# A change to a kernel

A Trainium2 kernel in Tile for eight cores. Each change is traced through the code before it is run; then its result is given, and at the end why.

## The inputs

From the reference program:

~~~python
D_MODEL = 1024
BATCH = 1
SEQ = 2048
DEPTH = 1
HEAD_DIM = 64
A_HEADS = 6
A_WIDTH = A_HEADS * HEAD_DIM
DILATED_PATTERNS = ((128, 1), (512, 4), (2048, 16))
B_HEADS = 6
B_NOPE = 64
B_ROPE = 32
B_VDIM = 64
Q_RANK = 192
KV_RANK = 128
B_WIDTH = B_HEADS * B_VDIM
ROPE_THETA = 10000.0
QBLOCK = 128
C_GROUPS = 4
C_GROUP_DIM = 64
C_WIDTH = C_GROUPS * C_GROUP_DIM
CHUNK = 128
MIX_WIDTH = A_WIDTH + B_WIDTH + C_WIDTH
D_FF = 4 * D_MODEL
ALPHA = (2 * DEPTH) ** 0.25
BETA = (8 * DEPTH) ** -0.25
EPS = 1e-5
NEG_INF = -1e30
OFF_CQ = 3 * A_WIDTH
OFF_CKV = OFF_CQ + Q_RANK
OFF_KPE = OFF_CKV + KV_RANK
OFF_U = OFF_KPE + B_ROPE
OFF_V = OFF_U + C_WIDTH
P_IN = OFF_V + C_WIDTH
kernel_name = 'hybrid_dilated_mla_sgu_deepnorm_encoder'
_first_inputs = setup_float32
_narrow_inputs = setup_float32
~~~

The reference program's inputs, by name, type and shape, before any split over the cores:

~~~text
x: bfloat16 [1, 2048, 1024]
w_in: bfloat16 [1, 1024, 2016]
q_norm: bfloat16 [1, 192]
w_q_up: bfloat16 [1, 192, 576]
kv_norm: bfloat16 [1, 128]
w_kv_up: bfloat16 [1, 128, 768]
sgu_ln_g: bfloat16 [1, 256]
sgu_ln_b: bfloat16 [1, 256]
sgu_w: bfloat16 [1, 4, 128, 128]
sgu_b: bfloat16 [1, 4, 128]
mix_norm: bfloat16 [1, 1024]
w_out: bfloat16 [1, 1024, 1024]
ln1_g: bfloat16 [1, 1024]
ln1_b: bfloat16 [1, 1024]
w_ff1: bfloat16 [1, 1024, 4096]
b_ff1: bfloat16 [1, 4096]
w_ff2: bfloat16 [1, 4096, 1024]
b_ff2: bfloat16 [1, 1024]
ln2_g: bfloat16 [1, 1024]
ln2_b: bfloat16 [1, 1024]
~~~

## The kernel

This version passes the check below.

~~~python
import numpy as np
import ml_dtypes
from concourse import bass, mybir
import concourse.libnrt as libnrt
from concourse.kernels.custom_comms.operand import get_peer_info
AF = mybir.ActivationFunctionType
ALU = mybir.AluOpType
AX = mybir.AxisListType
BF = mybir.dt.bfloat16
F32 = mybir.dt.float32
ds = bass.ds
S, D, DFF = 2048, 1024, 4096
NC, TL = 8, 256
ALPHA = 2.0 ** 0.25
EPS = 1e-5
QS = 96.0 ** -0.5
SLOPES = [float(np.float32(2.0 ** (-8.0 * k / 6))) for k in range(1, 7)]
INVALID = 1e30
ONES = float(np.array([0x3F803F80], np.uint32).view(np.float32)[0])
SHIFT = 64.0
DEN_MAX = 1e33
TALL = 270.0
def input_shard_spec():
    return {"x": (None, ("core_a", "core_b", "hbm"), None)}
def _rope_table():
    inv = 10000.0 ** (-np.arange(0, 32, 2, dtype=np.float32) / np.float32(32))
    ang = np.arange(S, dtype=np.float32)[:, None] * inv[None, :].astype(np.float32)
    c, s = np.cos(ang), np.sin(ang)
    k = np.concatenate([c, c, -s, s], axis=1)
    return np.concatenate([k, k * QS], axis=1).astype(np.float32)
def _dist_table():
    out = np.full((NC, 2, 128, 832), INVALID, np.float32)
    pi = np.arange(128)
    hf, cc, mm = pi // 64, (pi % 64) // 16, pi % 16
    for c in range(NC):
        for e in range(2):
            i = 16 * mm + 4 * cc + 2 * hf + e
            kj = np.arange(384)
            off = kj[None] - 64 - i[:, None]
            kpos = TL * c - 64 + kj
            ok = (np.abs(off) <= 64) & ((kpos >= 0) & (kpos < S))[None]
            out[c, e, :, 0:384] = np.where(ok, np.abs(off), INVALID)
            l = np.arange(128)
            lq = 16 * c + mm
            off = l[None] - lq[:, None]
            for a in range(2):
                ok = (np.abs(off) <= 64) & ((cc % 2) == a)[:, None]
                out[c, e, :, 384 + 128 * a:512 + 128 * a] = np.where(ok, 16 * np.abs(off), INVALID)
            kj = np.arange(192)
            n = 4 * mm + cc
            off = kj[None] - 64 - n[:, None]
            kp = 64 * c - 64 + kj
            ok = (np.abs(off) <= 64) & ((kp >= 0) & (kp < 512))[None]
            out[c, e, :, 640:832] = np.where(ok, 4 * np.abs(off), INVALID)
    return out.astype(ml_dtypes.bfloat16)
def kernel(tc, ins, outs):
    nc = tc.nc
    G = [list(range(NC))]
    x, w_in = ins["x"][0], ins["w_in"][0]
    w_q_up, w_kv_up = ins["w_q_up"][0], ins["w_kv_up"][0]
    sgu_w, w_out = ins["sgu_w"][0], ins["w_out"][0]
    w_ff1, w_ff2 = ins["w_ff1"][0], ins["w_ff2"][0]
    out = outs[0][0]
    ident_d = nc.inline_tensor(np.eye(128).astype(ml_dtypes.bfloat16), name="ident_tab")
    rope_d = nc.inline_tensor(_rope_table(), name="rope_tab")
    dist_d = nc.inline_tensor(_dist_table(), name="dist_tab")
    qsc = np.zeros((128, 3), np.float32)
    for p in range(3):
        qsc[:64, p] = 0.125 / SLOPES[2 * p]
        qsc[64:, p] = 0.125 / SLOPES[2 * p + 1]
    qsc_d = nc.inline_tensor(qsc, name="qscale_tab")
    vall = nc.dram_tensor("v_all", [10 * TL, 384], BF)
    pid = nc.sync.partition_id()
    const = tc.alloc_tile_pool(name="const", bufs=1)
    ps = tc.alloc_tile_pool(name="ps", bufs=1, space=bass.MemoryType.PSUM)
    wk = tc.alloc_tile_pool(name="wk", bufs=2)
    mem = tc.alloc_tile_pool(name="mem", bufs=1)
    def at(off, shape, name, dt=BF, bufs=1):
        return mem.tile(list(shape), dt, name=name, tag=name, offset=off, bufs=bufs)
    def tps(shape):
        return ps.tile(list(shape), BF, name="tps", tag="tps", bufs=1)
    def one(shape=(128, 512), dt=F32):
        return ps.tile(list(shape), dt, name="one", tag="one", bufs=4)
    def acc(shape, tag):
        return ps.tile(list(shape), F32, name=tag, tag=tag, bufs=2 if tag == "acc_m" else 1)
    K = tc.keep_in_program_order
    hold = [None]
    def sdma(out, in_):
        d = K(nc.sync.dma_start(out=out, in_=in_))
        if hold[0] is not None:
            tc.add_manual_dep(d.ins, hold[0].ins.name, mybir.DependencyInfo(mybir.DependencyClass.Sync, mybir.DependencyReason.DATA), reason="issue later")
            hold[0] = None
        return d
    def adma(out, in_):
        return K(nc.scalar.dma_start(out=out, in_=in_))
    def brow(t, key, n, dma=sdma):
        dma(t, ins[key][0:1, :].to_broadcast([128, n]))
    w_in_v = w_in.rearrange("(k p) f -> p k f", p=128)
    ident = const.tile([128, 128], BF, name="ident")
    adma(ident[:], ident_d[:, :])
    x_sb = at(130816, [128, 2, D], "x_sb", BF)
    for qt in range(2):
        sdma(x_sb[:, qt, :], x[qt * 128:(qt + 1) * 128, :])
    w_c = at(97536, [128, 8, 352], "w_c", BF)
    sdma(w_c[:, 0:4, :], w_in_v[:, 0:4, 1152:1504])
    sdma(w_c[:, 4:8, :], w_in_v[:, 4:8, 1152:1504])
    rope = const.tile([128, 2, 128], F32, name="rope")
    sdma(rope[:], rope_d[ds(pid * TL, TL), :].rearrange("(j p) f -> p j f", p=128))
    gn = const.tile([128, 320], BF, name="gn")
    brow(gn[:, 192:320], "kv_norm", 128)
    brow(gn[:, 0:192], "q_norm", 192)
    wkvu = at(181760, [128, 768], "wkvu", BF)
    sdma(wkvu[:], w_kv_up)
    w_kv_in = at(167168, [128, 8, 768], "w_kv_in", BF)
    for k in range(0, 8, 4):
        sdma(w_kv_in[:, k:k + 4, :], w_in_v[:, k:k + 4, 384:1152])
    wqu = at(179456, [96, 2, 576], "wqu", BF)
    sdma(wqu[:], w_q_up.rearrange("(k p) f -> p k f", p=96))
    kT = at(0, [128, 8, 6, TL], "kT", BF)
    w_uv = at(103168, [128, 8, 512], "w_uv", BF)
    sg_g = const.tile([128, 256], BF, name="sg_g")
    sg_b = const.tile([128, 256], BF, name="sg_b")
    rows = const.tile([60, 128], BF, name="rows")
    qscale = const.tile([128, 3], F32, name="qscale")
    w_qa = at(83968, [128, 8, 384], "w_qa", BF)
    sguw = at(142336, [128, 4, 128], "sguw")
    dist = at(139008, [128, 2, 832], "dist", BF)
    kall = at(43264, [128, 10, 768], "kall", BF)
    sdma(qscale[:], qsc_d[:, :])
    def late_loads(after):
        hold[0] = after
        sdma(w_qa[:], w_in_v[:, :, 0:384])
        for r0 in (0, 9):
            sdma(vall[r0 * TL:(r0 + 1) * TL, :].rearrange("(p a) f -> p (a f)", a=2), kall[:, r0, :])
        sdma(dist[:], dist_d[ds(pid, 1)].rearrange("o e p f -> p (o e) f"))
    def sgu_loads():
        sdma(rows[0:32, :], ins["b_ff1"][0].rearrange("(a b) -> a b", b=128))
        sdma(rows[32:36, :], ins["sgu_b"][0])
        for i, key in enumerate(("mix_norm", "ln1_g", "ln1_b")):
            sdma(rows[36 + 8 * i:44 + 8 * i, :], ins[key][0].rearrange("(a b) -> a b", b=128))
        sdma(sguw[:], sgu_w.rearrange("g t s -> t g s"))
        brow(sg_g[:], "sgu_ln_g", 256, sdma)
        brow(sg_b[:], "sgu_ln_b", 256, sdma)
    qT = at(126208, [128, 6, TL], "qT", BF)
    warm = const.tile([128, 512], BF, name="warm")
    nc.vector.memset(warm[:].bitcast(F32), 0.0)
    kT_ones = kT[96:128].rearrange("p r h i -> p (r h i)").bitcast(F32)
    nc.gpsimd.memset(kT_ones[:, 0:3072], ONES)
    nc.vector.memset(kT_ones[:, 3072:6144], ONES)
    nc.vector.memset(qT[96:128].rearrange("p h i -> p (h i)").bitcast(F32), 0.0)
    for r0 in (0, 9):
        nc.vector.memset(kall[:, r0, :].bitcast(F32), 0.0)
    half = const.tile([128, 8], F32, name="half")
    nc.gpsimd.memset(half[:], -0.5)
    kT1 = const.tile([128, 1], BF, name="ones_col")
    nc.gpsimd.memset(kT1[:], 1.0)
    vb = at(24576, [128, 16, 6, 65], "vb", BF)
    v65 = at(121088, [128, 2, 6, 65], "v65")
    nc.gpsimd.memset(v65[:, :, :, 64:65], 1.0)
    wk_k = at(159232, [128, 384], "wk_k")
    nc.vector.tensor_copy(wk_k[:].rearrange("p (h d) -> p h d", h=6), wkvu[:].rearrange("p (h v d) -> p v h d", v=2, d=64)[:, 0])
    wv_v = wkvu[:].rearrange("p (h v d) -> p v h d", v=2, d=64)[:, 1]
    def rsqrt(dst, src, scale, n, eps=EPS, dve=False):
        t = wk.tile([128, 8], F32, name="rs_t", tag="rs_t", bufs=4)
        if dve:
            nc.vector.tensor_scalar(out=t[:, 0:n], in0=src, scalar1=scale, scalar2=eps, op0=ALU.mult, op1=ALU.add)
        else:
            K(nc.gpsimd.tensor_scalar(out=t[:, 0:n], in0=src, scalar1=scale, scalar2=eps, op0=ALU.mult, op1=ALU.add))
        K(nc.gpsimd.tensor_tensor(out=dst, in0=t[:, 0:n], in1=half[:, 0:n], op=ALU.pow))
    A2 = ALPHA * ALPHA
    def mm(out, lhsT, rhs, start, stop):
        K(nc.tensor.matmul(out, lhsT=lhsT, rhs=rhs, start=start, stop=stop))
    def tr_(out, in_):
        K(nc.tensor.transpose(out, in_, ident[:]))
    def keep_warm(n, tag):
        p = acc((128, 512), tag)
        for i in range(n):
            mm(p[:], warm[:, 0:128], warm[:], True, True)
    keep_warm(7, "acc_d")
    xT = at(113920, [128, 8, TL], "xT", BF)
    for qt in range(2):
        for i in range(2):
            p = one((128, 4, 128), BF)
            for k in range(4):
                tr_(p[:, k, :], x_sb[:, qt, (4 * i + k) * 128:(4 * i + k + 1) * 128])
            (nc.scalar.copy if i else nc.vector.tensor_copy)(xT[:, 4 * i:4 * i + 4, qt * 128:(qt + 1) * 128], p[:])
    cqT = at(150784, [96, 4, TL], "cqT")
    ckv_own = at(152832, [128, TL], "ckv_own")
    kown = at(118016, [96, 6, TL], "kown")
    ss = const.tile([128, 2, 2], F32, name="ss")
    rs = const.tile([128, 2, 2], F32, name="rs")
    cps, cns = [], []
    for qt in range(2):
        tok = slice(qt * 128, (qt + 1) * 128)
        p = one()
        cps.append(p)
        for k in range(8):
            mm(p[:, 0:352], xT[:, k, tok], w_c[:, k, :], k == 0, k == 7)
        junk = wk.tile([128, 384], F32, name="junk", tag="junk", bufs=1)
        nc.scalar.activation(junk[:, 0:128], p[:, 192:320], AF.Square, scale=128.0 ** -0.5, accum_out=ss[:, qt, 0:1])
        rsqrt(rs[:, qt, 0:1], ss[:, qt, 0:1], 1.0, 1)
        cn = at(153856 + qt * 1088, [128, 544], f"cn{qt}")
        cns.append(cn)
        ra = wk.tile([128, 32], F32, name="ra", tag="ra")
        rb = wk.tile([128, 32], F32, name="rb", tag="rb")
        nc.vector.tensor_mul(ra[:], p[:, 320:352], rope[:, qt, 0:32])
        nc.vector.tensor_mul(rb[:, 0:16], p[:, 336:352], rope[:, qt, 32:48])
        nc.vector.tensor_mul(rb[:, 16:32], p[:, 320:336], rope[:, qt, 48:64])
        nc.vector.tensor_add(cn[:, 320:352], ra[:], rb[:])
        nc.vector.scalar_tensor_tensor(out=cn[:, 192:320], in0=p[:, 192:320], scalar=rs[:, qt, 0:1], in1=gn[:, 192:320], op0=ALU.mult, op1=ALU.mult)
    keep_warm(4, "acc_m")
    t = tps((32, 2, 128))
    t2 = ps.tile([128, 2, 128], BF, name="acc_d", tag="acc_d", bufs=1)
    for qt in range(2):
        tr_(t[:, qt, :], cns[qt][:, 320:352])
    nc.scalar.copy(kown[64:96, 0, :], t[:].rearrange("p q t -> p (q t)"))
    for qt in range(2):
        tr_(t2[:, qt, :], cns[qt][:, 192:320])
    nc.vector.tensor_copy(ckv_own[:], t2[:].rearrange("p q t -> p (q t)"))
    keep_warm(2, "acc_m")
    nc.vector.tensor_copy(kown[64:96, 1:6, :], kown[64:96, 0:1, :].to_broadcast([32, 5, TL]))
    for pr in range(3):
        p = one((64, 2, TL)) if pr == 0 else acc((64, 2, TL), "acc_m")
        for i in range(2):
            h = 2 * pr + i
            mm(p[:, i, :], wk_k[:, h * 64:(h + 1) * 64], ckv_own[:], True, True)
        kc = (nc.vector.tensor_copy if pr == 1 else nc.scalar.copy)(kown[0:64, 2 * pr:2 * pr + 2, :], p[:])
        if pr == 1:
            hold[0] = kc
    sdma(w_uv[:], w_in_v[:, :, 1504:2016])
    for qt in range(2):
        p = one() if qt else acc((128, 512), "acc_d")
        mm(p[:, 0:384], ckv_own[:, qt * 128:(qt + 1) * 128], wv_v, True, True)
        (nc.scalar.copy if qt else nc.vector.tensor_copy)(v65[:, qt, :, 0:64], p[:, 0:384].rearrange("p (h d) -> p h d", h=6))
    for qt in range(2):
        cn, p = cns[qt], cps[qt]
        junk = wk.tile([128, 384], F32, name="junk", tag="junk", bufs=1)
        nc.scalar.activation(junk[:, 128:320], p[:, 0:192], AF.Square, scale=192.0 ** -0.5, accum_out=ss[:, qt, 1:2])
        rsqrt(rs[:, qt, 1:2], ss[:, qt, 1:2], 1.0, 1)
        cf = wk.tile([128, 192], F32, name="cf", tag="cf", bufs=1)
        nc.vector.scalar_tensor_tensor(out=cf[:], in0=p[:, 0:192], scalar=rs[:, qt, 1:2], in1=gn[:, 0:192], op0=ALU.mult, op1=ALU.mult)
        nc.vector.tensor_copy(cn[:, 0:192], cf[:])
        nc.vector.tensor_sub(cn[:, 352:544], cf[:], cn[:, 0:192])
    zs = [at(160000 + qt * 2048, [128, 512], f"z{qt}", F32) for qt in range(2)]
    def z_proj(qt):
        p = one()
        for k in range(8):
            mm(p[:], xT[:, k, qt * 128:(qt + 1) * 128], w_uv[:, k, :], k == 0, k == 7)
        nc.scalar.activation(zs[qt][:], p[:], AF.Gelu_apprx_tanh)
    qa = at(129280, [128, 3, 2, 128], "qa", BF)
    def q_a(pr):
        p = one()
        for k in range(8):
            mm(p[:, 0:TL], w_qa[:, k, pr * 128:(pr + 1) * 128], xT[:, k, :], k == 0, k == 7)
        pv = p[:, 0:TL].rearrange("p (mm cc hf e) -> p e hf cc mm", cc=4, hf=2, e=2)
        for e in range(2):
            nc.scalar.mul(qa[:, pr, e, :].rearrange("p (hf cc mm) -> p hf cc mm", hf=2, cc=4), pv[:, e], qscale[:, pr:pr + 1])
    def q_in(qt):
        t = tps((128, 4, 128))
        for i, c0 in enumerate((0, 96, 352, 448)):
            tr_(t[0:96, i, :], cns[qt][:, c0:c0 + 96])
        nc.vector.tensor_copy(cqT[:, :, qt * 128:(qt + 1) * 128], t[0:96])
    qbs = {}
    def q_up(qt):
        tok = slice(qt * 128, (qt + 1) * 128)
        bs = [one(), acc((128, 512), "acc_m" if qt else "acc_d")]
        for g in range(2):
            for k in range(4):
                mm(bs[g][:, 0:288], cqT[:, k, tok], wqu[:, k % 2, g * 288:(g + 1) * 288], k == 0, k == 3)
        qb = at(156032, [128, 2, 3, 96], "qb", bufs=2)
        ra = at(158464, [128, 2, 3, 32], "qra", F32)
        rb = at(159232, [128, 2, 3, 32], "qrb", F32)
        def tab(lo, n):
            return rope[:, qt, lo:lo + n].unsqueeze(1).to_broadcast([128, 3, n])
        for g in range(2):
            bv = bs[g][:, 0:288].rearrange("p (h d) -> p h d", h=3)
            nc.scalar.mul(qb[:, g, :, 0:64], bv[:, :, 0:64], QS)
            nc.vector.tensor_mul(ra[:, g], bv[:, :, 64:96], tab(64, 32))
            nc.vector.tensor_mul(rb[:, g, :, 0:16], bv[:, :, 80:96], tab(96, 16))
            nc.vector.tensor_mul(rb[:, g, :, 16:32], bv[:, :, 64:80], tab(112, 16))
        nc.vector.tensor_add(qb[:, :, :, 64:96], ra[:], rb[:])
        qbs[qt] = qb
    def q_out(qt):
        t = tps((96, 6, 128))
        for h in range(6):
            tr_(t[:, h, :], qbs[qt][:, h // 3, h % 3, :])
        nc.vector.tensor_copy(qT[0:96, :, qt * 128:(qt + 1) * 128], t[:])
    kT_own = at(147712, [128, 768], "kT_own", BF)
    kps = [one(), acc((128, 512), "acc_m"), acc((128, 512), "acc_d")]
    for pr in range(3):
        for k in range(8):
            mm(kps[pr][:, 0:TL], w_kv_in[:, k, pr * 128:(pr + 1) * 128], xT[:, k, :], k == 0, k == 7)
        nc.scalar.copy(kT_own[:, pr * TL:(pr + 1) * TL], kps[pr][:, 0:TL])
    q_in(0)
    q_in(1)
    v_own = at(149248, [128, 2, 384], "v_own", BF)
    for qt in range(2):
        p = one()
        for k in range(8):
            mm(p[:, 0:384], xT[:, k, qt * 128:(qt + 1) * 128], w_kv_in[:, k, 384:768], k == 0, k == 7)
        vc = nc.vector.tensor_copy(v_own[:, qt, :], p[:, 0:384])
        if qt == 0:
            q_up(0)
            q_up(1)
    q_out(0)
    q_out(1)
    late_loads(vc)
    vdst = vall[TL:9 * TL, :]
    with tc.collective(replica_groups=G, shared_outs=[kT[0:96], vb[:], kall[:, 1:9, :], vdst], sems=4) as cc:
        i0 = cc.remote_dma_broadcast_einops(kT[0:96].rearrange("p r h i -> p r (h i)"), kown[:].rearrange("p h i -> p (h i)"), remote_sem=cc.sems[0], repeat="R p f -> S p R f")
        i1 = cc.remote_dma_broadcast_einops(vb[:].rearrange("p (r j) h d -> p r (j h d)", r=8), v65[:].rearrange("p j h d -> p (j h d)"), remote_sem=cc.sems[1], repeat="R p f -> S p R f")
        i2 = cc.remote_dma_broadcast_einops(kall[:, 1:9, :], kT_own[:], remote_sem=cc.sems[2], repeat="R p f -> S p R f")
        i3 = cc.remote_dma_broadcast_einops(vdst.rearrange("(r j p) f -> r j p f", r=8, j=2), v_own[:], remote_sem=cc.sems[3], repeat="R p j f -> S R j p f")
        cc.wait_inc(cc.sems[0], i0, acquire=[kT[0:96]])
        cc.wait_inc(cc.sems[1], i1, acquire=[vb[:]])
        cc.wait_inc(cc.sems[2], i2, acquire=[kall[:, 1:9, :]])
        cc.wait_inc(cc.sems[3], i3, acquire=[vdst])
    kwin = at(58624, [128, 3, 768], "kwin", BF)
    for pr in range(3):
        sdma(kwin[:, pr, :].rearrange("p (r i) -> p r i", r=3), kall[:, ds(pid, 3), pr * TL:(pr + 1) * TL])
    V1 = at(63232, [128, 3, 384], "V1", BF)
    sdma(V1[:], vall[ds(pid * TL + 192, 384), :].rearrange("(j p) f -> p j f", p=128))
    V4 = at(65536, [128, 2, 4, 384], "V4", BF)
    sdma(V4[:, 0], vall[ds(pid * TL, 512), :].rearrange("(p r) f -> p r f", r=4))
    sdma(V4[0:64, 1], vall[ds(pid * TL + 512, 256), :].rearrange("(p r) f -> p r f", r=4))
    V16 = at(71680, [128, 16, 384], "V16", BF)
    sdma(V16[:], vdst.rearrange("(l r) f -> l r f", r=16))
    sgu_loads()
    y_c = const.tile([128, 2, 256], BF, name="y_c")
    ssy = const.tile([128, 6], F32, name="ssy")
    rsy = const.tile([128, 6], F32, name="rsy")
    pcol = const.tile([128, 60], F32, name="pcol")
    wsT = at(143360, [128, 4, 128], "wsT")
    w1, w2 = [], []
    w1v = w_ff1.rearrange("(k p) f -> p k f", p=128)
    w2v = w_ff2.rearrange("(k p) f -> p k f", p=128)
    def load_w1(n, off):
        t = at(off, [128, 8, 1024], f"w1_{n}")
        w1.append(t)
        for k in range(0, 8, 4):
            sdma(t[:, k:k + 4, :], w1v[:, k:k + 4, n * 1024:(n + 1) * 1024])
    def load_w2(n, off):
        t = at(off, [128, 8, D], f"w2_{n}")
        w2.append(t)
        for k in range(0, 8, 4):
            sdma(t[:, k:k + 4, :], w2v[:, n * 8 + k:n * 8 + k + 4, :])
    yT = at(134912, [128, 8, TL], "yT", BF)
    def put(src, qt, kk0, nk, eng=0):
        t = ps.tile([128, nk, 128], BF, name="acc_d", tag="acc_d", bufs=1) if eng else tps((128, nk, 128))
        for k in range(nk):
            tr_(t[:, k, :], src[:, k * 128:(k + 1) * 128])
        for k in range(nk):
            dst, m = yT[:, kk0 + k, qt * 128:(qt + 1) * 128], pcol[:, 36 + kk0 + k:37 + kk0 + k]
            if eng:
                nc.scalar.mul(dst, t[:, k, :], m)
            else:
                nc.vector.tensor_scalar_mul(dst, t[:, k, :], m)
    def sgu():
        p = tps((128, 4, 128))
        for g in range(4):
            tr_(p[:, g, :], sguw[:, g, :])
        nc.scalar.copy(wsT[:], p[:])
        yield
        p = one((128, 60), BF)
        K(nc.tensor.transpose(p[:], rows[:], ident[0:60, 0:60]))
        nc.vector.tensor_copy(pcol[:], p[:])
        vns = []
        for qt in range(2):
            z = zs[qt]
            st = wk.tile([128, 6], F32, name="st", tag="st")
            mv = wk.tile([128, 2], F32, name="mv", tag="mv")
            rv = wk.tile([128, 1], F32, name="rv", tag="rv")
            nc.vector.bn_stats(out=st[:], in_=z[:, 256:512])
            nc.vector.bn_aggr(out=mv[:], in_=st[:])
            rsqrt(rv[:], mv[:, 1:2], 1.0, 1, EPS, True)
            vn = wk.tile([128, 256], BF, name="vn", tag="vn", bufs=2)
            nc.vector.tensor_scalar(out=vn[:], in0=z[:, 256:512], scalar1=mv[:, 0:1], scalar2=rv[:], op0=ALU.subtract, op1=ALU.mult)
            K(nc.gpsimd.tensor_mul(vn[:], vn[:], sg_g[:]))
            K(nc.gpsimd.tensor_add(vn[:], vn[:], sg_b[:]))
            vns.append(vn)
            yield
        for _ in range(6):
            yield
        for qt in range(2):
            z, vn = zs[qt], vns[qt]
            p = one()
            for g in range(4):
                mm(p[:, g * 64:(g + 1) * 64], wsT[:, g, :], vn[:, g * 64:(g + 1) * 64], True, True)
            for g in range(4):
                c = slice(g * 64, (g + 1) * 64)
                nc.vector.scalar_tensor_tensor(out=z[:, c], in0=p[:, c], scalar=pcol[:, 32 + g:33 + g], in1=z[:, c], op0=ALU.add, op1=ALU.mult)
            junk = wk.tile([128, 384], F32, name="junk", tag="junk", bufs=1)
            nc.scalar.activation(junk[:, 0:256], z[:, 0:256], AF.Square, scale=1.0 / 16, accum_out=ssy[:, qt:qt + 1])
            rsqrt(rsy[:, qt:qt + 1], ssy[:, qt:qt + 1], A2, 1, EPS * A2)
            yield
            yield
        for qt in range(2):
            nc.scalar.mul(y_c[:, qt, :], zs[qt][:, 0:256], rsy[:, qt:qt + 1])
            yield
        for _ in range(4):
            yield
        for qt in range(2):
            put(y_c[:, qt, :], qt, 6, 2)
            yield
    def shift(h):
        nm = wk.tile([128, 2], BF, name="nm", tag="nm")
        for qt in range(2):
            b = one((128, 2, TL))
            (mm if h < 2 else nc.tensor.matmul)(b[:], lhsT=qT[:, h, qt * 128:(qt + 1) * 128], rhs=kT[:, 0:8:4, h, :], start=True, stop=True)
            nc.vector.tensor_reduce(out=nm[:, qt:qt + 1], in_=b[:], axis=AX.XY, op=ALU.max, negate=True)
        yield
        p = one()
        for qt in range(2):
            (mm if h < 2 else nc.tensor.matmul)(p[96:97, qt * 128:(qt + 1) * 128], lhsT=nm[:, qt:qt + 1], rhs=ident[:], start=True, stop=True)
        lo = wk.tile([97, 2], F32, name="lo", tag="lo")
        nc.vector.tensor_reduce(out=lo[96:97, 0:1], in_=p[96:97, 0:TL], axis=AX.X, op=ALU.min)
        nc.vector.tensor_scalar(out=lo[96:97, 1:2], in0=lo[96:97, 0:1], scalar1=TALL, scalar2=0.0, op0=ALU.add, op1=ALU.min)
        nc.vector.tensor_scalar(out=lo[96:97, 0:1], in0=lo[96:97, 1:2], scalar1=1000.0, scalar2=-SHIFT, op0=ALU.mult, op1=ALU.add)
        nc.vector.tensor_scalar_add(qT[96:97, h, :], p[96:97, 0:TL], lo[96:97, 0:1])
        yield
    yfb = const.tile([128, 2, 6, 64], F32, name="yfb")
    ssb = const.tile([128, 4], F32, name="ssb")
    rda = const.tile([128, 6, 2], F32, name="rda")
    def pass2(h):
        o = acc((128, 2, 65), "acc_m")
        prev = None
        def pv(pe, c):
            for i in range(2):
                for qt in range(2):
                    nc.tensor.matmul(o[:, qt, :], lhsT=pe[:, i, qt * 128:(qt + 1) * 128], rhs=vb[:, c + i, h, :], start=(c + i == 0 and qt == 0), stop=(c + i == 15), skip_group_check=True)
        pend = []
        for c in range(0, 16, 2):
            s = one()
            for i in range(2):
                (mm if h < 3 else nc.tensor.matmul)(s[:, i * TL:(i + 1) * TL], lhsT=kT[:, c // 2, h, i * 128:(i + 1) * 128], rhs=qT[:, h, :], start=True, stop=True)
            pe = at(37056, [128, 2, TL], "pe", BF, bufs=6)
            nc.scalar.activation(pe[:], s[:].rearrange("p (c q) -> p c q", c=2), AF.Exp)
            pend.append((pe, c))
            if len(pend) > 2:
                pv(*pend.pop(0))
            yield
        for a in pend:
            pv(*a)
            yield
        rd = rda[:, h, :].unsqueeze(2)
        nc.vector.tensor_scalar_max(rd, o[:, :, 64:65], 1e-35)
        nc.vector.reciprocal(rd, rd)
        nc.vector.tensor_mul(yfb[:, :, h, :], o[:, :, 0:64], rd.to_broadcast([128, 2, 64]))
        if h == 4:
            for qt in range(2):
                junk = wk.tile([128, 384], F32, name="junk", tag="junk", bufs=1)
                nc.scalar.activation(junk[:, 0:320], yfb[:, qt, 0:5, :].rearrange("p h d -> p (h d)"), AF.Square, scale=384.0 ** -0.5, accum_out=ssb[:, qt:qt + 1])
        if h == 5:
            for qt in range(2):
                junk2 = wk.tile([128, 64], F32, name="junk2", tag="junk2")
                nc.vector.tensor_tensor_reduce(out=junk2[:], in0=yfb[:, qt, 5, :], in1=yfb[:, qt, 5, :], op0=ALU.mult, op1=ALU.add, scale=1.0 / 384, scalar=ssb[:, qt:qt + 1], accum_out=ssb[:, 2 + qt:3 + qt])
            rsqrt(rsy[:, 2:4], ssb[:, 2:4], A2, 2, EPS * A2, True)
    unsafe = [None]
    def check():
        mn = wk.tile([128, 4], F32, name="mn", tag="mn", bufs=1)
        ok = wk.tile([128, 2], BF, name="ok", tag="ok", bufs=1)
        nc.vector.tensor_reduce(out=mn[:, 0:1], in_=rda[:].rearrange("p h q -> p (h q)"), axis=AX.X, op=ALU.min)
        nc.vector.tensor_reduce(out=mn[:, 1:2], in_=rda[:].rearrange("p h q -> p (h q)"), axis=AX.X, op=ALU.max)
        nc.vector.tensor_scalar(out=mn[:, 0:1], in0=mn[:, 0:1], scalar1=1.0 / DEN_MAX, scalar2=1.0, op0=ALU.is_ge, op1=ALU.mult)
        nc.vector.tensor_scalar(out=mn[:, 1:2], in0=mn[:, 1:2], scalar1=DEN_MAX, scalar2=mn[:, 0:1], op0=ALU.is_le, op1=ALU.mult)
        nc.vector.tensor_scalar(out=mn[:, 2:4], in0=ssb[:, 2:4], scalar1=3.0e38, scalar2=mn[:, 1:2], op0=ALU.is_le, op1=ALU.mult)
        nc.vector.tensor_mul(ok[:, 0:1], mn[:, 2:3], mn[:, 3:4])
        p = acc((128, 2, 65), "acc_m").rearrange("p a b -> p (a b)")
        nc.tensor.matmul(p[0:1, 0:1], lhsT=ok[:, 0:1], rhs=kT1[:, 0:1], start=True, stop=True)
        cnt = const.tile([1, 1], mybir.dt.int32, name="cnt")
        nc.vector.tensor_copy(cnt[:], p[0:1, 0:1])
        unsafe[0] = cnt
    def exact():
        banks = ("acc_d", "tps")
        def bank(i):
            return ps.tile([128, 512], F32, name=banks[i % 2], tag=banks[i % 2], bufs=1)
        with tc.For_i(0, 6, 1) as h:
            hs = ds(h, 1)
            nm = wk.tile([128, 2], BF, name="nm1", tag="nm1")
            for qt in range(2):
                pm = wk.tile([128, 4], F32, name="pm", tag="pm")
                for j in range(4):
                    b = bank(j)
                    nc.tensor.matmul(b[:], lhsT=qT[0:96, hs, qt * 128:(qt + 1) * 128], rhs=kT[0:96, 2 * j:2 * j + 2, hs, :], start=True, stop=True)
                    nc.vector.tensor_reduce(out=pm[:, j:j + 1], in_=b[:], axis=AX.X, op=ALU.max)
                nc.vector.tensor_reduce(out=nm[:, qt:qt + 1], in_=pm[:], axis=AX.X, op=ALU.max, negate=True)
            p = bank(0)
            for qt in range(2):
                nc.tensor.matmul(p[96:97, qt * 128:(qt + 1) * 128], lhsT=nm[:, qt:qt + 1], rhs=ident[:], start=True, stop=True)
            nc.vector.tensor_copy(qT[96:97, hs, :], p[96:97, 0:TL].unsqueeze(1))
            o = acc((128, 2, 65), "acc_m")
            for c in range(0, 16, 2):
                s = bank(c // 2 + 1)
                for i in range(2):
                    nc.tensor.matmul(s[:, i * TL:(i + 1) * TL], lhsT=kT[:, c // 2, hs, i * 128:(i + 1) * 128], rhs=qT[:, hs, :], start=True, stop=True)
                pe = at(37056, [128, 2, TL], "pe", BF, bufs=6)
                nc.scalar.activation(pe[:], s[:].rearrange("p (c q) -> p c q", c=2), AF.Exp)
                for i in range(2):
                    for qt in range(2):
                        nc.tensor.matmul(o[:, qt, :], lhsT=pe[:, i, qt * 128:(qt + 1) * 128], rhs=vb[:, c + i, hs, :], start=(c + i == 0 and qt == 0), stop=(c + i == 15), skip_group_check=True)
            r = wk.tile([128, 2, 1], F32, name="rdx", tag="rdx")
            nc.vector.reciprocal(r[:], o[:, :, 64:65])
            nc.vector.tensor_mul(yfb[:, :, hs, :], o[:, :, 0:64].unsqueeze(2), r[:].unsqueeze(2).to_broadcast([128, 2, 1, 64]))
        for qt in range(2):
            junk = wk.tile([128, 384], F32, name="junk", tag="junk", bufs=1)
            nc.scalar.activation(junk[:, 0:384], yfb[:, qt].rearrange("p h d -> p (h d)"), AF.Square, scale=384.0 ** -0.5, accum_out=ssb[:, 2 + qt:3 + qt])
        rsqrt(rsy[:, 2:4], ssb[:, 2:4], A2, 2, EPS * A2, True)
    def dil():
        units = [(e, pr, hh) for e in range(2) for pr in range(3) for hh in range(2)]
        accs, dens = {}, {}
        Pt = [[at(o + 1792 * i, [128, 896], f"P{i}{hh}") for hh, o in enumerate((90624, 118016))] for i in range(2)]
        for a in Pt:
            for P in a:
                nc.vector.memset(P[:, 832:896].bitcast(F32), 0.0)
        def score(e, pr):
            if pr == 0:
                accs[e] = acc((128, 6, 64), "acc_d")
                dens[e] = wk.tile([128, 6, 1], F32, name="den", tag="den", bufs=2)
            Ts, m0, Ps = [], [], []
            qs = [qa[64 * hh:64 * hh + 64, pr, e, :] for hh in range(2)]
            s1 = [one(), one()]
            for hh in range(2):
                (mm if e + pr == 0 else nc.tensor.matmul)(s1[hh][:, 0:384], lhsT=qs[hh], rhs=kwin[64 * hh:64 * hh + 64, pr, 192:576], start=True, stop=True)
            for hh in range(2):
                T = at(83968, [128, 832], "T", F32, bufs=2)
                mx0 = wk.tile([128, 1], F32, name="mx0", tag="mx0", bufs=4)
                nc.vector.tensor_tensor_reduce(out=T[:, 0:384], in0=s1[hh][:, 0:384], in1=dist[:, e, 0:384], op0=ALU.subtract, op1=ALU.max, scale=1.0, scalar=-3.0e38, accum_out=mx0[:])
                Ts.append(T)
                m0.append(mx0)
            yield
            s2 = [one(), one()]
            k16 = [kall[64 * hh:64 * hh + 64, 1:9, pr * TL:(pr + 1) * TL].rearrange("p r (i c) -> p c r i", c=16) for hh in range(2)]
            k4 = [kwin[64 * hh:64 * hh + 64, pr, :].rearrange("p (n r) -> p r n", r=4) for hh in range(2)]
            for a in range(2):
                for hh in range(2):
                    for g in range(4):
                        r0 = e + 2 * (g // 2) + 8 * (g % 2)
                        nc.tensor.matmul(s2[hh][32 * g:32 * g + 32, 128 * a:128 + 128 * a], lhsT=qs[hh][:, 32 * g:32 * g + 32], rhs=k16[hh][:, r0 + 4 * a], start=True, stop=True)
            for hh in range(2):
                for hf in range(2):
                    nc.tensor.matmul(s2[hh][64 * hf:64 * hf + 64, 256:448], lhsT=qs[hh][:, 64 * hf:64 * hf + 64], rhs=k4[hh][:, e + 2 * hf], start=True, stop=True)
            for hh in range(2):
                h, T = 2 * pr + hh, Ts[hh]
                mx = wk.tile([128, 1], F32, name="mx", tag="mx", bufs=4)
                nmx = wk.tile([128, 1], F32, name="nmx", tag="nmx", bufs=4)
                nc.vector.tensor_tensor_reduce(out=T[:, 384:832], in0=s2[hh][:, 0:448], in1=dist[:, e, 384:832], op0=ALU.subtract, op1=ALU.max, scale=1.0, scalar=m0[hh][:], accum_out=mx[:])
                nc.vector.tensor_scalar_mul(nmx[:], mx[:], -SLOPES[h])
                P = Pt[(3 * e + pr) % 2][hh]
                nc.scalar.activation(P[:, 0:832], T[:], AF.Exp, scale=SLOPES[h], bias=nmx[:], accum_out=dens[e][:, h, :])
                Ps.append(P)
            yield
            return Ps
        def tr(P, u):
            t = tps((128, 7, 128))
            for j in range(7):
                nc.tensor.transpose(t[:, j, :], P[:, j * 128:(j + 1) * 128], ident[:])
            PT = at(122624, [128, 7, 128], "PT", BF, bufs=2)
            nc.vector.tensor_copy(PT[:], t[:])
            return PT
        def pv(e, pr, hh, PT):
            o, h = accs[e], 2 * pr + hh
            hc = slice(h * 64, (h + 1) * 64)
            for j in range(3):
                nc.tensor.matmul(o[:, h, :], lhsT=PT[:, j, :], rhs=V1[:, j, hc], start=(h == 0 and j == 0), stop=False, skip_group_check=True)
            for g in range(4):
                r0 = e + 2 * (g // 2) + 8 * (g % 2)
                gs = slice(32 * g, 32 * g + 32)
                for a in range(2):
                    nc.tensor.matmul(o[gs, h, :], lhsT=PT[:, 3 + a, gs], rhs=V16[:, r0 + 4 * a, hc], start=False, stop=False, skip_group_check=True)
            for hf in range(2):
                hs = slice(64 * hf, 64 * hf + 64)
                nc.tensor.matmul(o[hs, h, :], lhsT=PT[:, 5, hs], rhs=V4[:, 0, e + 2 * hf, hc], start=False, stop=False, skip_group_check=True)
                nc.tensor.matmul(o[hs, h, :], lhsT=PT[0:64, 6, hs], rhs=V4[0:64, 1, e + 2 * hf, hc], start=False, stop=(hf == 1), skip_group_check=True)
        def fin(e):
            rd = wk.tile([128, 6, 1], F32, name="rd", tag="rd")
            nc.vector.reciprocal(rd[:], dens[e][:])
            yf = wk.tile([128, 6, 64], F32, name="yf", tag="yf", bufs=1)
            nc.vector.tensor_mul(yf[:], accs[e][:], rd[:].to_broadcast([128, 6, 64]))
            junk = wk.tile([128, 384], F32, name="junk", tag="junk", bufs=1)
            nc.scalar.activation(junk[:, 0:384], yf[:].rearrange("p h d -> p (h d)"), AF.Square, scale=384.0 ** -0.5, accum_out=ssy[:, 4 + e:5 + e])
            rsqrt(rsy[:, 4 + e:5 + e], ssy[:, 4 + e:5 + e], A2, 1, EPS * A2)
            yield
            ya = wk.tile([128, 384], BF, name="ya", tag="ya", bufs=1)
            nc.vector.tensor_scalar_mul(ya[:], yf[:].rearrange("p h d -> p (h d)"), rsy[:, 4 + e:5 + e])
            yield
            if e:
                yield "pause"
            t = tps((128, 3, 128))
            for k in range(3):
                (tr_ if e else lambda o, i: nc.tensor.transpose(o, i, ident[:]))(t[:, k, :], ya[:, k * 128:(k + 1) * 128])
            for k in range(3):
                dst = yT[:, k, :].rearrange("p (mm cc hf e) -> p e hf cc mm", cc=4, hf=2, e=2)[:, e]
                nc.vector.tensor_scalar_mul(dst, t[:, k, :].rearrange("p (hf cc mm) -> p hf cc mm", hf=2, cc=4), pcol[:, 36 + k:37 + k])
            yield
        Pq, PTq = {}, {}
        n = len(units)
        for u in range(n + 3):
            if u < n and u % 2 == 0:
                Pq[u], Pq[u + 1] = yield from score(*units[u][:2])
            if 0 <= u - 2 < n:
                PTq[u - 2] = tr(Pq.pop(u - 2), u - 2)
                yield
            if 0 <= u - 3 < n:
                pv(*units[u - 3], PTq.pop(u - 3))
                yield
                if units[u - 3][1:] == (2, 1):
                    yield from fin(units[u - 3][0])
    D_gen = dil()
    state = {"d": 0.0}
    def step(g, n=1):
        for _ in range(n):
            if g is None or next(g, "end") == "end":
                return False
        return True
    def drain(g):
        for _ in g:
            pass
    def chain(*gs):
        for g in gs:
            yield from g
    p1 = chain(*[shift(h) for h in range(6)])
    step(p1)
    z_proj(0)
    step(p1, 2)
    z_proj(1)
    step(p1)
    load_w1(0, 97536)
    load_w1(1, 167168)
    wo = at(150784, [128, 8, D], "wo", BF)
    w_out_v = w_out.rearrange("(k p) f -> p k f", p=128)
    for k in range(0, 8, 4):
        sdma(wo[:, k:k + 4, :], w_out_v[:, k:k + 4, :])
    sg = sgu()
    rd = [0, 0, 0.3, 1.1, 1.2, 1.2]
    ad = 0.0
    n1 = 4
    for h in range(6):
        while n1 < 2 * (h + 1):
            n1 += 1
            step(p1)
        for i, _ in enumerate(pass2(h)):
            if h >= 3:
                step(sg)
            if h == 1 and i in (5, 7, 9):
                q_a(i // 2 - 2)
            if i in (2, 6):
                step(p1)
                n1 += 1
            ad += rd[h]
            while ad >= 1:
                ad -= 1
                step(D_gen)
    drain(sg)
    check()
    for at_end in D_gen:
        if at_end == "pause":
            break
    def out_proj(qt, hb, kks):
        for kk in kks:
            for j in range(2):
                js = slice(j * 512, (j + 1) * 512)
                if kk < 0:
                    mm(hb[j][:], ident[:], x_sb[:, qt, js], True, False)
                else:
                    mm(hb[j][:], yT[:, kk, qt * 128:(qt + 1) * 128], wo[:, kk, js], False, kk == 5)
    def y_latent():
        nc.vector.tensor_scalar_mul(y_b[:, 0, :], yv[:, 0, :], rsy[:, 2:3])
        nc.scalar.mul(y_b[:, 1, :], yv[:, 1, :], rsy[:, 3:4])
        put(y_b[:, 0, :], 0, 3, 3)
        put(y_b[:, 1, :], 1, 3, 3, 1)
    y_b = const.tile([128, 2, 384], BF, name="y_b")
    yv = yfb[:].rearrange("p q h d -> p q (h d)")
    hb0 = [one(), one()]
    out_proj(0, hb0, (-1, 6, 7))
    hb1 = [one(), one()]
    out_proj(1, hb1, (-1, 6, 7))
    y_latent()
    drain(D_gen)
    out_proj(0, hb0, (0, 1, 2))
    with tc.If(nc.values_load(unsafe[0][0:1, 0:1], min_val=0, max_val=128) < 128):
        exact()
        y_latent()
    out_proj(0, hb0, (3, 4, 5))
    out_proj(1, hb1, (0, 1, 2, 3, 4, 5))
    tabs = {}
    for i, key in enumerate(("ln1_g", "ln1_b", "b_ff2", "ln2_g", "ln2_b")):
        t = at(113920 + 2048 * i, [128, D], key) if i < 4 else const.tile([128, D], BF, name=key)
        brow(t[:], key, D)
        tabs[key] = t
    load_w1(2, 0)
    load_w1(3, 16384)
    load_w2(0, 43264)
    load_w2(1, 59648)
    def stats(hb, eps):
        st = wk.tile([128, 2, 6], F32, name="lst", tag="lst")
        mv = wk.tile([128, 2], F32, name="lmv", tag="lmv")
        rv = wk.tile([128, 1], F32, name="lrv", tag="lrv")
        for j in range(2):
            nc.vector.bn_stats(out=st[:, j, :], in_=hb[j][:])
        nc.vector.bn_aggr(out=mv[:], in_=st[:].rearrange("p a b -> p (a b)"))
        rsqrt(rv[:], mv[:, 1:2], 1.0, 1, eps, True)
        return mv, rv
    xn = at(76032, [128, 2, D], "xn", BF)
    x1T = [at(80128 + 2048 * i, [128, 4, TL], f"x1T{i}") for i in range(2)]
    res = at(84224, [128, 2, D], "res", BF)
    y2 = at(92416, [128, 2, D], "y2", BF)
    hT = at(150784, [128, 32, TL], "hT", BF)
    def norm1(qt, hb):
        mv, rv = stats(hb, EPS / A2)
        nb = wk.tile([128, 1], F32, name="lnb", tag="lnb")
        nc.vector.tensor_scalar(out=nb[:], in0=mv[:, 0:1], scalar1=rv[:], scalar2=-1.0, op0=ALU.mult, op1=ALU.mult)
        nc.scalar.activation(xn[:, qt, 0:512], hb[0][:], AF.Identity, scale=rv[:], bias=nb[:])
        nc.vector.tensor_scalar(out=xn[:, qt, 512:1024], in0=hb[1][:], scalar1=mv[:, 0:1], scalar2=rv[:], op0=ALU.subtract, op1=ALU.mult)
        for i in range(2):
            p = one((128, 4, 128), BF) if i else tps((128, 4, 128))
            for k in range(4):
                nc.tensor.transpose(p[:, k, :], xn[:, qt, (4 * i + k) * 128:(4 * i + k + 1) * 128], ident[:])
            for k in range(4):
                c = 4 * i + k
                dst, g, b = x1T[i][:, k, qt * 128:(qt + 1) * 128], pcol[:, 44 + c:45 + c], pcol[:, 52 + c:53 + c]
                if i:
                    nc.scalar.activation(dst, p[:, k, :], AF.Identity, scale=g, bias=b)
                else:
                    nc.vector.tensor_scalar(out=dst, in0=p[:, k, :], scalar1=g, scalar2=b, op0=ALU.mult, op1=ALU.add)
    def ff1(f0, nf, t0, nt):
        p = one()
        rl = at(147200, [128, 512], "rl", BF, bufs=3)
        for i in range(nf):
            f, c = f0 + i, slice(i * nt, (i + 1) * nt)
            for k in range(8):
                nc.tensor.matmul(p[:, c], lhsT=w1[f // 8][:, k, (f % 8) * 128:(f % 8 + 1) * 128], rhs=x1T[k // 4][:, k % 4, t0:t0 + nt], start=(k == 0), stop=(k == 7))
            nc.scalar.activation(rl[:, c], p[:, c], AF.Relu, bias=pcol[:, f:f + 1])
        r = rl[:].rearrange("p (f t) -> p f t", f=nf)
        nc.vector.tensor_mul(hT[:, f0:f0 + nf, t0:t0 + nt], r, r)
    norm1(0, hb0)
    for f in (0, 4):
        ff1(f, 4, 0, 128)
    norm1(1, hb1)
    for f in (0, 4):
        ff1(f, 4, 128, 128)
    load_w2(2, 130816)
    bb = at(32768, [128, D], "bb", F32)
    K(nc.vector.scalar_tensor_tensor(out=bb[:], in0=tabs["ln1_b"][:], scalar=ALPHA, in1=tabs["b_ff2"][:], op0=ALU.mult, op1=ALU.add))
    for qt in range(2):
        t = at(36864, [128, D], "rt", F32)
        K(nc.vector.scalar_tensor_tensor(out=t[:], in0=xn[:, qt, :], scalar=ALPHA, in1=tabs["ln1_g"][:], op0=ALU.mult, op1=ALU.mult))
        K(nc.vector.tensor_add(res[:, qt, :], t[:], bb[:]))
    for f in range(8, 32, 2):
        ff1(f, 2, 0, TL)
        if f == 10:
            load_w2(3, 97536)
    yo = at(0, [128, 2, 8, D], "yo", BF)
    outv = out.rearrange("(r j p) d -> p j r d", p=128, j=2)
    for qt in range(2):
        hb = []
        for j in range(2):
            js = slice(j * 512, (j + 1) * 512)
            b = one()
            hb.append(b)
            nc.tensor.matmul(b[:], lhsT=ident[:], rhs=res[:, qt, js], start=True, stop=False)
            for f in range(32):
                nc.tensor.matmul(b[:], lhsT=hT[:, f, qt * 128:(qt + 1) * 128], rhs=w2[f // 8][:, f % 8, js], start=False, stop=(f == 31))
        mv, rv = stats(hb, EPS)
        t = at(32768, [128, 512], "lt0", F32)
        u = at(34816, [128, 512], "lt1")
        nc.vector.scalar_tensor_tensor(out=t[:], in0=hb[0][:], scalar=mv[:, 0:1], in1=tabs["ln2_g"][:, 0:512], op0=ALU.subtract, op1=ALU.mult)
        nb = wk.tile([128, 1], F32, name="lnb", tag="lnb")
        nc.vector.tensor_scalar(out=nb[:], in0=mv[:, 0:1], scalar1=rv[:], scalar2=-1.0, op0=ALU.mult, op1=ALU.mult)
        nc.scalar.activation(u[:], hb[1][:], AF.Identity, scale=rv[:], bias=nb[:])
        nc.vector.scalar_tensor_tensor(out=y2[:, qt, 0:512], in0=t[:], scalar=rv[:], in1=tabs["ln2_b"][:, 0:512], op0=ALU.mult, op1=ALU.add)
        nc.vector.tensor_mul(u[:], u[:], tabs["ln2_g"][:, 512:1024])
        nc.vector.tensor_add(y2[:, qt, 512:1024], u[:], tabs["ln2_b"][:, 512:1024])
        with tc.collective(replica_groups=G, shared_outs=[yo[:, qt]], sems=2, stream=f"out{qt}") as cc:
            for arm in tc.SwitchCoreId(n=128, engines=[mybir.EngineType.Pool, mybir.EngineType.SP]):
                node, r = arm.pa.node_id, arm.logical % 8
                base = arm.logical - r
                def pa_of(rank):
                    return libnrt.PhysicalAddress.from_phys(libnrt.logical_to_physical_core_id(base + rank, node), node_id=node)
                if r != 0:
                    pi = get_peer_info(arm.pa, pa_of(0))
                    for j in range(2):
                        js = slice(j * 512, (j + 1) * 512)
                        cc.remote_dma(yo[:, qt, r, js], y2[:, qt, js], remote_sem=cc.sems[j], pid=pi.peer_pid, routing_id=pi.peer_routing_id, dma_engine_mask=pi.peer_dma_mask)
                else:
                    cc.wait_entry_barrier(synchronizes=[])
                    tot = sum(bin(get_peer_info(pa_of(q), arm.pa).peer_dma_mask).count("1") for q in range(1, 8))
                    for j in range(2):
                        js = slice(j * 512, (j + 1) * 512)
                        nc.sync.dma_start(out=outv[:, qt, 0, js], in_=y2[:, qt, js])
                    for j in range(2):
                        js = slice(j * 512, (j + 1) * 512)
                        cc.wait_inc(cc.sems[j], tot, acquire=[yo[:, qt, :, js]])
                        nc.sync.dma_start(out=outv[:, qt, 1:8, js], in_=yo[:, qt, 1:8, js])
    mem.release()
    wk.release()
    ps.release()
    const.release()
~~~

## The check

Each version is built for the chip and then run in the instruction-level simulator with its race detector on. The run must end, and the outputs must be finite and agree with the reference within bounds. A version can fail by a data race, a semaphore race, a deadlock, NaN or inf, wrong values, a read of memory that it has not written, or a refusal by the build. The simulator fills memory that was never written with NaN and refuses most reads of bytes that still belong to an earlier tile. Tile gives a tile its slot at its first write; tiles of one tag take their slots in the order in which the code first writes them, while other ready work may be reordered; a deadlock over slots is found when the kernel is built. The race detector takes semaphore waits and drains, with what follows from them, as order. Queue order serves between TensorE's matmuls and transposes, except in the row-tile case below; on another engine it does not order a compute instruction's write after an earlier compute instruction's read, whatever the distance. It also counts as data races, when nothing orders them, two engines on one PSUM bank and 32-partition quadrant, reads included; two matmuls from different row tiles of one tiling mode into one bank and quadrant; and two Pool instructions in which different Q7 cores both read or both write the same 16 partitions, the cores being counted from each operand's start partition. A wait on an engine's compute instruction covers its earlier compute instructions. Most reads of SBUF or PSUM bytes last written under another tensor's name are refused, padding included.

## Change 1, to the kernel above

~~~diff
--- before.py
+++ after.py
@@ -246,7 +246,7 @@
         p = one()
         for k in range(8):
             mm(p[:], xT[:, k, qt * 128:(qt + 1) * 128], w_uv[:, k, :], k == 0, k == 7)
-        nc.scalar.activation(zs[qt][:], p[:], AF.Gelu_apprx_tanh)
+        K(nc.scalar.activation(zs[qt][:], p[:], AF.Gelu_apprx_tanh))
     qa = at(129280, [128, 3, 2, 128], "qa", BF)
     def q_a(pr):
         p = one()
@@ -434,7 +434,9 @@
             for i in range(2):
                 (mm if h < 3 else nc.tensor.matmul)(s[:, i * TL:(i + 1) * TL], lhsT=kT[:, c // 2, h, i * 128:(i + 1) * 128], rhs=qT[:, h, :], start=True, stop=True)
             pe = at(37056, [128, 2, TL], "pe", BF, bufs=6)
-            nc.scalar.activation(pe[:], s[:].rearrange("p (c q) -> p c q", c=2), AF.Exp)
+            ex = nc.scalar.activation(pe[:], s[:].rearrange("p (c q) -> p c q", c=2), AF.Exp)
+            if h < 2:
+                K(ex)
             pend.append((pe, c))
             if len(pend) > 2:
                 pv(*pend.pop(0))
@@ -619,28 +621,28 @@
         for g in gs:
             yield from g
     p1 = chain(*[shift(h) for h in range(6)])
-    step(p1)
-    z_proj(0)
     step(p1, 2)
-    z_proj(1)
-    step(p1)
-    load_w1(0, 97536)
-    load_w1(1, 167168)
-    wo = at(150784, [128, 8, D], "wo", BF)
-    w_out_v = w_out.rearrange("(k p) f -> p k f", p=128)
-    for k in range(0, 8, 4):
-        sdma(wo[:, k:k + 4, :], w_out_v[:, k:k + 4, :])
     sg = sgu()
     rd = [0, 0, 0.3, 1.1, 1.2, 1.2]
     ad = 0.0
-    n1 = 4
+    n1 = 2
     for h in range(6):
+        if h == 2:
+            load_w1(0, 97536)
+            load_w1(1, 167168)
+            wo = at(150784, [128, 8, D], "wo", BF)
+            w_out_v = w_out.rearrange("(k p) f -> p k f", p=128)
+            for k in range(0, 8, 4):
+                sdma(wo[:, k:k + 4, :], w_out_v[:, k:k + 4, :])
         while n1 < 2 * (h + 1):
             n1 += 1
             step(p1)
         for i, _ in enumerate(pass2(h)):
             if h >= 3:
                 step(sg)
+            if h == 0 and i == 7:
+                z_proj(0)
+                z_proj(1)
             if h == 1 and i in (5, 7, 9):
                 q_a(i // 2 - 2)
             if i in (2, 6):
~~~

### Trace

1. The hunks, in order.
 - Hunk 1 wraps the Gelu of `z_proj` in `K(...)`. It reads a `one` bank and writes `z0` or `z1`.
 - Hunk 2 names the Exp of `pass2` as `ex` and wraps it in `K` for `h < 2`. It reads an `s` bank (tag `one`) and writes `pe` (6 slots at 37056).
 - Hunk 3 leaves two early `step(p1, 2)` calls in place of four and sets `n1 = 2`.
 - It also moves the loads of `w1_0`, `w1_1` and `wo` to the start of `h == 2`, and both `z_proj` calls to `h == 0 and i == 7`. Tags `one` (4 banks), `w_uv`, `z*`, `w1_*` and `wo` are touched. No shape changes.

2. The shift counts. `shift(h)` yields twice, so each head needs two steps. `step(p1, 2)` runs `shift(0)` up to its second yield, which follows `nc.vector.tensor_scalar_add(qT[96:97, h, :], ...)`. At h=0, `while n1 < 2` does nothing. At i=2 and i=6 the two halves of `shift(1)` run and n1 becomes 4. At h=1 the loop bound is 4, so nothing more runs, and `shift(2)` follows inside. A middle trip, h=3, starts with n1=8, and `shift(3)` was done in h=2. At h=4 `shift(5)` runs and n1=12. At h=5 the bound is 12; the steps at i=2 and i=6 find the generator ended, and `next(g, "end")` absorbs that.
 Does every `pass2(h)` come after its own row 96 is written? Yes: both halves of `shift(h)` are traced before `pass2(h)` starts.

3. Row 96 before its shift. The first matmul of `shift(1)` reads `qT[:, 1, ...]` over 128 partitions, now between matmuls of `pass2(0)`. Row 96 there is still 0 from `nc.vector.memset(qT[96:128]...)`, and the later add writes only head 1, while `pass2(0)` reads head 0. The maxima are the same numbers as before, and the dependency of the add on the earlier read is recorded by Tile. Closed.

4. The place of `z_proj`. In `pass2`, c = 0,2,...,14 gives yields i=0..7, and the two pending `pv` give i=8,9. So i=7 exists and occurs once at h=0. By then scores and Exp for c=14 are traced, and c=12 and c=14 remain in `pend`. `z_proj(0)` and `z_proj(1)` then take two `one` tiles. Their inputs are `xT` (113920 to 118016), written at the beginning, and `w_uv` (103168 to 111360), loaded by `sdma(w_uv[:], ...)`. Who might overwrite `xT` earlier? `tabs` start at 113920, but their DMAs are traced after the head loop and need the release of `xT`, whose last readers are `q_a` at h=1. `P` starts at 118016, exactly after `xT`. Closed.

5. `w1_0` against `w_uv`. `w1_0` is 8*1024*2 = 16384 bytes at 97536, ending at 113920, over `w_c` and `w_uv`. Its load is now at h=2, after both `z_proj` calls, so the release of `w_uv` after the last z matmul precedes the load. `w1_1` covers 167168 to 183552, over `w_kv_in`, `wqu` and `wkvu`, all consumed before the collective. Closed.

6. `wo` against `z0`, `z1`. `wo` covers 150784 to 167168, and the z tiles lie at 160000 to 164096. The z tiles are read by `sgu`, stepped only from h=3, while the `wo` load is traced at h=2. Does this hang? The first write of `wo` waits for the releases of the z tiles, hence for the last `nc.scalar.mul(y_c...)`. `sgu` needs `sguw`, `rows`, `sg_g` and `sg_b`, all from `sgu_loads()` earlier on the same sync queue, and nothing from a DMA behind `wo`. The next sync DMAs are `tabs`, after the head loop. So the wait ends.

7. The reverse case: could `wo` take its space before z is first written, so that Gelu would wait for `out_proj`, which itself needs `y_c`? The sync DMAs are kept in program order, so `wo` stands behind `w1_0`, which needs every z matmul finished. The Gelu of `z0` is ready eight matmuls earlier; that of `z1` becomes ready at the same last matmul that frees `w_uv`. In front of `wo` stand four DMA issues. In front of Gelu on ScalarE stand only kept Exps whose scores precede the z matmuls. So Gelu is expected first; the printed lines show no explicit edge for this pair, and a small risk of a slot cycle stays. The wider text distance and unchanged sync sequence do not increase it clearly.

8. The new kept order on ScalarE. The sequence becomes Exp c=0..14 of head 0, Gelu z0, Gelu z1, Exp of head 1. Is there a cycle with slots? Exp number 7 needs the `pe` slot of c=0, freed by `pv` of c=0, which needs only Exp 0, `vb` and `o`. Gelu z0 needs z0's matmuls, which stand in the text after the scores of c=14. Those need `one` banks: with four slots, the z0 tile waits for the Exp of an earlier s tile or a DVE reduction of `shift(1)`, all earlier in the text. Head 1's first score waits for older banks, again read by Exps, Gelus or the DVE instructions of `shift(1)`, all earlier in the text. Every edge points forward in the text. `pv` is not kept, but depends on nothing later. `acc_m` has two slots for `o` of heads 0 and 1. No cycle.

9. The mixture of kept and free writers of `one`. `shift(2)`, whose matmuls are free, now falls in `pass2(1)` beside `q_a` at i=5,7,9; `shift(1)`, kept, falls in `pass2(0)`. First writes in one tag follow the text, and kept matmuls wait at most for an earlier text tile. The matmuls of `shift(2)` need `qT`, `kT`, `nm` and `ident`, available by then. `nm` and `lo` have two slots, used in text order. Closed.

10. Does `K` tie different engines together? If it did, the kept `wo` DMA on sync would stand before kept GpSimd work of `sgu` in the passing code and could never go; so it is per engine.

11. Engine rules. Gelu and Exp read PSUM and write SBUF as before. The tables alternate more; the Trainium skill says on its ScalarE page that a compiler pass puts a load before each activation needing one, so values do not suffer. Later uses of `wo` in `out_proj` follow h=2, so the Python name exists; `w1` still receives 0, 1, 2, 3 in order.

12. Cross-core effects. Remote writes land in `kT`, `vb`, `kall` and `vall` before this region, and in `yo` after an entry barrier; none covers z, `w_uv` or `wo`. `dil` begins at h=2, after `q_a` at h=1, with unchanged inputs. `sgu` reads z from h=3, written at h=0. No unwritten read appears.

13. Weighing. No data race, semaphore change, space growth or value change was found. The riskiest new access is the `wo` load over the z tiles, with Gelu now kept behind Exps; it is held back by `w1_0` on the ordered sync queue, whose first write needs the release of `w_uv`. The residual fault would be a slot deadlock. The forecast is a pass.

Verdict before the run: it passes the check (chance of passing: 82 in 100).

### Result

The version passed the check.

## Why change 1 passed

A near version deadlocked:

~~~text
concourse.bass_interp.DeadlockException: Deadlock detected!
Tile one_608 (needed by I-609, InstMatmult from kernel.py::172) is waiting for a slot of tag 'one' (without tag= or offset=, a tile's tag is its name) of pool 'ps' (bufs=4); all of that tag's slots are held by one_566, one_576, one_598, one_603.
Tile z0_292 (needed by I-575, InstActivation from kernel.py::249) is waiting for a slot of tag 'z0' (without tag= or offset=, a tile's tag is its name) of pool 'mem' (bufs=1); live tiles on the bytes of that tag's free slots: wo_483.
If the tiles on a line above must be live at the same time, raise bufs= for their tag or give some of them another tag.
[cut]
~~~

From that version to this one:

~~~diff
--- before.py
+++ after.py
@@ -623,10 +623,4 @@
     p1 = chain(*[shift(h) for h in range(6)])
     step(p1, 2)
-    load_w1(0, 97536)
-    load_w1(1, 167168)
-    wo = at(150784, [128, 8, D], "wo", BF)
-    w_out_v = w_out.rearrange("(k p) f -> p k f", p=128)
-    for k in range(0, 8, 4):
-        sdma(wo[:, k:k + 4, :], w_out_v[:, k:k + 4, :])
     sg = sgu()
     rd = [0, 0, 0.3, 1.1, 1.2, 1.2]
@@ -634,4 +628,11 @@
     n1 = 2
     for h in range(6):
+        if h == 2:
+            load_w1(0, 97536)
+            load_w1(1, 167168)
+            wo = at(150784, [128, 8, D], "wo", BF)
+            w_out_v = w_out.rearrange("(k p) f -> p k f", p=128)
+            for k in range(0, 8, 4):
+                sdma(wo[:, k:k + 4, :], w_out_v[:, k:k + 4, :])
         while n1 < 2 * (h + 1):
             n1 += 1
~~~

The place where it could most easily have broken is the overlap of `wo` with `z0` and `z1`. `wo` is `at(150784, [128, 8, D], ...)`, so it covers 150784 to 167168, while the z tiles cover 160000 to 164096. A tile takes its bytes at its first write, so the z tiles must be first written by Gelu before the `wo` DMA claims them.

The near version traced `load_w1(0, 97536)`, `load_w1(1, 167168)` and the `wo` loads after `step(p1, 2)`, ahead of the `z_proj` calls at `h == 0 and i == 7`. Its message shows the result: `z0_292`, needed by the Gelu I-575, waits because "live tiles on the bytes of that tag's free slots: wo_483". `wo` is released only after `out_proj`, which needs `y_c`, which needs z. The waiting `one_608` is likely a consequence, with the four `one` slots held behind the blocked Gelu.

Here the same lines stand under `if h == 2:`, after `z_proj`. The sync DMAs are kept in order, so `wo` follows `w1_0`, whose bytes 97536 to 113920 cover `w_uv` (103168 to 111360). `w_uv` is released only after the last z matmul. That does not itself order Gelu before `wo`; the build found no cycle. The original kernel likewise called both `z_proj` before these loads.

On a chip. No chip run of this version is shown, and a pass in the simulator leaves that open.

The trace in hindsight. Steps 6 and 7 decided it: `wo` must come after z's first write.

Step 3 holds: qT's row 96 is zero for head 1 until its own add, so no value changes. Step 4's end of 111360 for `w_uv` recounts to 103168 + 8*512*2 = 111360, which is right.

Step 1 is false in "two early `step(p1, 2)` calls in place of four": one call remains, which makes two steps, in place of three calls that made four steps. Step 2 counts them correctly, so nothing follows from the slip.

Step 7 rested on an expectation ("Gelu is expected first") and step 10 on an inference about `K` from the passing code. The pass settles step 7's doubt for this build's schedule; it does not prove an explicit edge.

To carry over. When loads into reused bytes or the producers of the tile that shares them are moved, check which tile is first written first, and whether the earlier tile's release depends on the later one.
